# Transformer block with spatial gating, latent attention and routed experts

A Trainium2 kernel in raw Bass, and a series of changes to it. Each change is traced through the code, then its result is given.

The kernel writes one instruction stream per engine and orders them with semaphores: SP loads weights, TensorE multiplies and transposes into eight PSUM banks, ScalarE and VectorE evacuate the banks, and Pool helps to combine the results. After the projections, attention and embedding phases, tokens are routed to E experts, and each of `n_pass` passes runs all experts as a software pipeline. In step j the engines work on neighbouring experts: Pool gathers rows for expert j + 2 and scatters expert j - 1, TensorE transposes expert j + 1, and the hidden product belongs to expert j. Each engine but SP unrolls a prologue, a `Fori` of RING = 4 steps per trip and an epilogue, and `at(b, q, per_expert, c)` turns the pass, trip and step into an absolute semaphore count. Within one engine, `link` on Pool and VectorE pairs an increment with a wait where one instruction needs an earlier one finished.

## The inputs

The reference program's inputs, by name, type and shape:

~~~text
x: float32 [1, 512, 1024]
p: float32 [1, 1, 512, 256]
positions: int32 [1, 512]
g_mix: float32 [1, 1024]
w_in: float32 [1, 1024, 4800]
sgu_ln_g: float32 [1, 1024]
sgu_ln_b: float32 [1, 1024]
sgu_w: float32 [1, 8, 128, 128]
sgu_b: float32 [1, 8, 128]
mla_g_qa: float32 [1, 384]
mla_w_qb: float32 [1, 384, 1536]
mla_g_kva: float32 [1, 256]
mla_w_kvb: float32 [1, 256, 2048]
qk_g_q_nope: float32 [1, 128]
qk_g_k_nope: float32 [1, 128]
qk_g_q_rope: float32 [1, 64]
qk_g_k_rope: float32 [1, 64]
w_o: float32 [1, 1024, 1024]
g_ffn: float32 [1, 1024]
w_router: float32 [1, 1024, 64]
b_router: float32 [1, 64]
w_exp_gate: float32 [1, 64, 1024, 256]
w_exp_up: float32 [1, 64, 1024, 256]
w_exp_down: float32 [1, 64, 256, 1024]
w_sh_gate: float32 [1, 1024, 256]
w_sh_up: float32 [1, 1024, 256]
w_sh_down: float32 [1, 256, 1024]
g_ple_in: float32 [1, 1024]
w_ple_gate: float32 [1, 1024, 1024]
w_ple_proj: float32 [1, 256, 1024]
g_ple_out: float32 [1, 1024]
~~~

## The kernel

This version passes the check below. Parts that the changes do not touch are left out, as marked.

~~~python
import concourse.bass as bass
from concourse import mybir
from contextlib import ExitStack
import numpy as np
def hybrid_block_kernel(nc, a, out):
    F32, BF16 = mybir.dt.float32, mybir.dt.bfloat16
    I32, U32 = mybir.dt.int32, mybir.dt.uint32
    ALU, ACT, AX = mybir.AluOpType, mybir.ActivationFunctionType, mybir.AxisListType
    P = 128
    SEQ, D = a["x"].shape[1], a["x"].shape[2]
    NT, KD = SEQ // P, D // P
    PLE = a["p"].shape[3]
    G = a["sgu_w"].shape[1]
    QL, KVL = a["mla_w_qb"].shape[1], a["mla_w_kvb"].shape[1]
    NOPE, ROPE = a["qk_g_q_nope"].shape[1], a["qk_g_q_rope"].shape[1]
    H = a["mla_w_qb"].shape[2] // (NOPE + ROPE)
    QK, VD, HR = NOPE + ROPE, P, ROPE // 2
    E = a["w_router"].shape[2]
    FF = a["w_exp_gate"].shape[3]
    NG, TOPG, TOPK = 8, 4, 8
    EG = E // NG
    SCALE, ROUTED = float(QK) ** -0.5, 2.5
    EPS, LN_EPS, THETA = 1e-6, 1e-5, 10000.0
    BIG = 1e30
    LAT = QL + KVL + ROPE
    KQ, KKV, KF = QL // P, KVL // P, FF // P
    OFF_U, OFF_V, OFF_LAT, OFF_GA, OFF_GB = 0, D, 2 * D, 2 * D + LAT, 3 * D + LAT
    NA = H * NT
    RING = 4
    WGU, WDN = KD * 2 * FF, KF * D
    WEXP = WGU + WDN
    NPASS_MAX = SEQ // P
    Q_LOOP = (E - 4) // RING
    h2_dram = nc.dram_tensor("h2_rows", (SEQ, D), F32, kind="Internal").ap()
    pn_dram = nc.dram_tensor("ple_rows", (SEQ, D), F32, kind="Internal").ap()
    y_dram = nc.dram_tensor("expert_rows", (SEQ * TOPK, D), F32, kind="Internal").ap()
    ctx = ExitStack()
    with ctx:
        def sb(name, width, dt=F32):
            return ctx.enter_context(nc.sbuf_tensor(name, [P, width], dt))
        def sem(name):
            return ctx.enter_context(nc.semaphore(name))
        def v2(t, at, x, y):
            return t[:, at:at + x * y].rearrange("p (x y) -> p x y", x=x)
        def v3(t, at, x, y, z):
            return t[:, at:at + x * y * z].rearrange("p (x y z) -> p x y z", x=x, y=y)
# ... lines 47 to 50 left out
        V = v3(hT_, 0, NT, H, VD)
# ... lines 52 to 58 left out
        def take(n):
            nonlocal base
            base += n
            return base - n
# ... lines 63 to 97 left out
        YT = TOPK * D
        yt = [arena[:, (t % 3) * YT:(t % 3 + 1) * YT] for t in range(NT)]
        work = sb("work", 3328)
        S_ = [v2(work, i * SEQ, NT, P) for i in range(2)]
# ... lines 102 to 116 left out
        R = sb("R", E * NT * 3)
# ... lines 118 to 124 left out
        NSMALL = 4
# ... lines 126 to 128 left out
        ROWS = [("positions", NT), ("g_mix", KD), ("g_ple_in", KD), ("sgu_b", G), ("mla_g_qa", KQ),
                ("mla_g_kva", KKV), ("qk_g_q_nope", 1), ("qk_g_k_nope", 1)]
        NROW = sum(n for _, n in ROWS)
# ... lines 132 to 160 left out
        MT = work[0:E, 0:SEQ]
        cmp_ = work[:, 964:968]
        addt = sm[:, 176:180]
        bank = [ctx.enter_context(nc.psum_tensor(f"bank{i}", [P, 512], F32)) for i in range(8)]
# ... lines 165 to 171 left out
        tr_done, tr_free = sem("tr_done"), [sem(f"tr_free{i}") for i in range(2)]
        pj_done, pj_free = sem("pj_done"), [sem(f"pj_free{i}") for i in range(4)]
        lat_sq, lat_ms, lat_rt, lat_n = sem("lat_sq"), sem("lat_ms"), sem("lat_rt"), sem("lat_n")
        ang_r, sincos, tables, kp_rot = sem("ang_r"), sem("sincos"), sem("tables"), sem("kp_rot")
# ... lines 176 to 179 left out
        qk_ms, qk_rt, qk_n, q_rot = sem("qk_ms"), sem("qk_rt"), sem("qk_n"), sem("q_rot")
        s_done, nm_ready, exp_done = sem("s_done"), sem("nm_ready"), sem("exp_done")
        pt_done, pt_ready, pv_done = sem("pt_done"), sem("pt_ready"), sem("pv_done")
        o_ready, ya_add = sem("o_ready"), sem("ya_add")
        ple_ms, ple_rt, ple_n = sem("ple_ms"), sem("ple_rt"), sem("ple_n")
        h2_n, h2_st, pn_st = sem("h2_n"), sem("h2_stored"), sem("pn_stored")
        rt_logit, rt_score, m_ready = sem("rt_logit"), sem("rt_score"), sem("m_ready")
        rk_done, ks_done, rank_ready, R_ready, nb_ready = sem("rk_done"), sem("ks_done"), sem("rank_ready"), sem("R_ready"), sem("nb_ready")
        sh_gu, sh_silu, sh_a, sh_at, sh_aT, sh_dn, sh_y = (sem(f"sh_{n}") for n in ("gu", "silu", "a", "at", "aT", "dn", "y"))
        held = sem("held")
        xg_zero = sem("xg_zero")
        w_gu = [sem(f"w_gu{r}") for r in range(RING)]
        w_dn = [sem(f"w_dn{r}") for r in range(RING)]
        sel_ready, tab_done, idx_ready = sem("sel_ready"), sem("tab_done"), sem("idx_ready")
        gath = [sem(f"gathered{i}") for i in range(2)]
        scat = [sem(f"scattered{i}") for i in range(2)]
        xt_done, xta, xtb = sem("xt_done"), sem("xt_evac_a"), sem("xt_evac_b")
        gu_done, silu_done, a_ready, at_done, at_ready = sem("gu_done"), sem("silu_done"), sem("a_ready"), sem("at_done"), sem("at_ready")
        dn_done, yA, yB = sem("dn_done"), sem("y_evac_a"), sem("y_evac_b")
# ... lines 199 to 202 left out
        T_H, T_WSP, T_LAT, T_KPE, T_Q = 0, 2 * NT, 2 * NT + 2, 2 * NT + 2 + KQ + KKV, 2 * NT + 3 + KQ + KKV
        T_K = T_Q + 3 * (H // 2)
        T_M = T_K + H
        T_P = T_M + 2 * NT
        T_H2 = T_P + PLE // P
        T_MT = T_H2 + 2 * NT
        T_H3 = T_MT + 2
        assert T_H3 % 2 == 0 and T_H2 % 2 == 0
        P_SGU, P_Q, P_KV, P_WO, P_PLE = 40, 48, 64, 80, 88
        W_Q, W_KV, W_WO, W_PROJ, W_SHGU, W_SHDN, W_GATE = 10, 14, 18, 20, 21, 22, 23
        def win_at(w):
            return (w % 2) * 4096
        def last_P(w):
            if w < W_Q:
                return 4 * (w + 1)
            if w < W_KV:
                return P_Q + 4 * (w - W_Q + 1)
            if w < W_WO:
                return P_KV + 4 * (w - W_KV + 1)
            return P_WO + 4 * (w - W_WO + 1) if w < W_PROJ else P_PLE + 2 * NT
        def win_count(w):
            return 16 * (w // 2 + 1) + (16 if w % 2 and w >= W_SHGU else 0)
        def step_T(s):
            return T_Q + 3 * (s + 1) if s < 4 else T_K + 2 * (s - 3)
        def at(b, q, per_expert, c):
            val = b * int(E * per_expert) + c if b is not None else c
            return val if q is None else q * int(RING * per_expert) + val
        w_in = a["w_in"][0]
        def bc(row, n):
            return row.rearrange("(o n) -> o n", o=1).broadcast_to([P, n])
        block = ctx.enter_context(nc.Block())
        @block.sync
        def _(sp):
            for t in range(NT):
                sp.dma_start(x[:, t, :], a["x"][0, t * P:(t + 1) * P, :]).then_inc(ld_x[t], 16)
            def free(w):
                if w < W_SHGU:
                    sp.wait_ge(pj_done, last_P(w))
                else:
                    sp.wait_ge(sh_gu if w == W_SHGU else sh_dn, NT)
            def chunk(w, dst, src):
                if w >= 2:
                    free(w - 2)
                sp.dma_start(dst, src).then_inc(win_ready[w % 2], 16)
# ... lines 247 to 264 left out
            def expert(e, r, one=True):
                for g, name in enumerate(("w_exp_gate", "w_exp_up")):
                    src = a[name][0][e] if one else a[name][0][bass.ds(e, 1)].rearrange("o d f -> (o d) f")
                    sp.dma_start(arena[:, r * WEXP + g * KD * FF:r * WEXP + (g + 1) * KD * FF],
                                 src.rearrange("(p k) f -> p (k f)", p=P)).then_inc(w_gu[r], 16)
                src = a["w_exp_down"][0][e] if one else a["w_exp_down"][0][bass.ds(e, 1)].rearrange("o d f -> (o d) f")
                sp.dma_start(arena[:, r * WEXP + WGU:(r + 1) * WEXP],
                             src.rearrange("(p k) f -> p (k f)", p=P)).then_inc(w_dn[r], 16)
# ... lines 273 to 296 left out
            with sp.Fori(1, E // RING) as q:
                for r in range(RING):
                    sp.wait_ge(dn_done, q * RING + (r - RING + 1))
                    expert(q * RING + r, r, one=False)
            sp.wait_ge(nb_ready, 1)
            n_pass = sp.value_load(nb_i, min_val=1, max_val=NPASS_MAX)
            with sp.If(n_pass > 1):
                with sp.Fori(1, n_pass) as b:
                    with sp.Fori(0, E // RING) as q:
                        for r in range(RING):
                            sp.wait_ge(dn_done, b * E + q * RING + (r - RING + 1))
                            expert(q * RING + r, r, one=False)
            for i in range(2):
                sp.wait_ge(scat[i], n_pass * (16 * E // 2))
            for t in range(NT):
                if t == 3:
# ... lines 313 to 322 left out
        def _(pool):
            steps = [0]
            def link(ins):
                steps[0] += 1
                ins.then_inc(pool_step, 1)
                pool.wait_ge(pool_step, steps[0])
# ... lines 329 to 361 left out
            def rotate(src1, src2, tab, dst1, dst2, dup):
                def full(z):
                    return z.unsqueeze(2).broadcast_to([P, NT, 2, HR]) if len(z.shape) == 3 else z
                t1, t2 = rt
                for d, s1, s2, i1, i2, op in ((dst1, src1, src2, 0, 1, ALU.subtract),
                                              (dst2, src2, src1, 2, 3, ALU.add)):
                    pool.tensor_tensor(t1, full(s1), full(tab[i1]), ALU.mult)
                    link(pool.tensor_tensor(t2, full(s2), full(tab[i2]), ALU.mult))
                    last = pool.tensor_tensor(d, t1, t2, op)
                    if d is dst1:
                        link(last)
                return last
            pool.wait_ge(lat_n, 3)
            kr = lat[:, :, QL + KVL:LAT]
            rotate(kr[:, :, 0:HR], kr[:, :, HR:ROPE], tabk,
                   kprot[:, :, :, 0:HR], kprot[:, :, :, HR:ROPE], True).then_inc(kp_rot, 1)
            pool.wait_ge(ld_ln, 32)
            for t in range(NT):
                pool.wait_ge(ln_x, t + 1)
                link(pool.tensor_tensor(vbuf[:, t, :], vbuf[:, t, :], lng, ALU.mult))
                pool.tensor_tensor(vbuf[:, t, :], vbuf[:, t, :], lnb, ALU.add).then_inc(ln_v, 1)
            pool.wait_ge(pj_free[NT - 1], 8)
            for g in range(G):
                pool.wait_ge(pj_free[g % 4], 10 + g // 4 + 1)
                sl = slice(g * P, (g + 1) * P)
                pool.tensor_tensor(ya[:, :, sl], ya[:, :, sl], siga[:, :, sl], ALU.mult).then_inc(ya_g, 1)
            for c in range(4):
# ... lines 389 to 394 left out
                rotate(z[:, :, :, NOPE:NOPE + HR], z[:, :, :, NOPE + HR:QK], tabq,
                       qrot[:, :, :, 0:HR], qrot[:, :, :, HR:ROPE], False).then_inc(q_rot, 1)
            pool.wait_ge(ya_g, G)
            for n in range(NA):
                h, i = divmod(n, NT)
                pool.wait_ge(o_ready, n + 1)
                dst = ya[:, i, h * VD:(h + 1) * VD]
                pool.tensor_tensor(dst, dst, otmp[n % 2], ALU.add).then_inc(ya_add, 1)
            pool.wait_ge(pn_st, 16 * NT)
            pool.memset(ya_[:, 0:2 * D], 0.0).then_inc(xg_zero, 1)
            pool.wait_ge(h2_st, 16 * NT)
            pool.wait_ge(nb_ready, 1)
            n_pass = pool.value_load(nb_i, min_val=1, max_val=NPASS_MAX)
            pool.wait_ge(xg_zero, 1)
            last_token, last_row = pool.to_reg(SEQ - 1), pool.to_reg(SEQ * TOPK - 1)
            def gather(b, q, j):
                pool.wait_ge(idx_ready, at(b, q, 1, j + 1))
                if q is not None or j >= 2:
                    pool.wait_ge(xt_done, at(b, q, 1, j - 1))
                pool.sem_inc(held, 1)
                pool.indirect_dma_start(xg[j % 2], None, h2_dram,
                                        bass.IndirectOffsetOnAxis(idx[j % 4][:, 0:1], 0),
                                        bounds_check=last_token, oob_is_err=False).then_inc(gath[j % 2], 16)
            def scatter(b, q, j):
                pool.wait_ge(yA, at(b, q, 1, j + 1))
                pool.wait_ge(yB, at(b, q, 1, j + 1))
                pool.sem_inc(held, 1)
                pool.indirect_dma_start(y_dram, bass.IndirectOffsetOnAxis(idx[j % 4][:, 1:2], 0),
                                        yo[j % 2], None,
                                        bounds_check=last_row, oob_is_err=False).then_inc(scat[j % 2], 16)
            def step(b, q, j):
                if q is not None or j + 2 < E:
                    gather(b, q, j + 2)
                if q is not None or 1 <= j <= E:
                    scatter(b, q, j - 1)
            with pool.Fori(0, n_pass) as b:
                for j in range(-2, 2):
                    step(b, None, j)
                with pool.Fori(0, Q_LOOP) as q:
                    for j in range(2, 2 + RING):
                        step(b, q, j)
                for j in range(E - 2, E + 1):
                    step(b, None, j)
            for t in range(NT):
                pool.wait_ge(yt_ld[t], 16)
                z = yt[t]
                pool.tensor_tensor(z[:, 6 * D:7 * D], z[:, 6 * D:7 * D], z[:, 7 * D:8 * D], ALU.add).then_inc(yt_add, 1)
        @block.scalar
        def _(act):
            def small(dst, src):
                act.dma_start(dst, src).then_inc(ld_small, 16)
# ... lines 446 to 451 left out
            act.dma_start(wsp, a["sgu_w"][0].rearrange("g i j -> i g j")).then_inc(ld_wsp, 16)
            small(gqr[:, :], bc(a["qk_g_q_rope"][0], ROPE))
            small(gkr[:, :], bc(a["qk_g_k_rope"][0], ROPE))
            small(brt[:, :], bc(a["b_router"][0], E))
            small(wr[:, :], a["w_router"][0].rearrange("(p k) e -> p (k e)", p=P))
            act.dma_start(lng, bc(a["sgu_ln_g"][0], D)).then_inc(ld_ln, 16)
            act.dma_start(lnb, bc(a["sgu_ln_b"][0], D)).then_inc(ld_ln, 16)
            for t in range(NT):
                act.wait_ge(ld_x[t], 16)
                act.activation(hst[t], x[:, t, :], ACT.Square, accum_out=st[0][:, t:t + 1]).then_inc(rms_sq, 1)
                act.wait_ge(rms_ms, t + 1)
                act.activation(st[2][:, t:t + 1], st[1][:, t:t + 1], ACT.Sqrt).then_inc(rms_rt, 1)
            act.wait_ge(ang_r, 2)
            act.activation(ang[5], ang[1], ACT.Sin).then_inc(sincos, 1)
            act.activation(ang[4], ang[3], ACT.Sin).then_inc(sincos, 1)
            for i in range(2):
                T = T_WSP + i
                act.wait_ge(tr_done, T + 1)
                act.activation(wspT[:, 4 * i:4 * i + 4, :], bank[4 + T % 2][:, :].rearrange("p (g i) -> p g i", g=4),
                               ACT.Copy).then_inc(tr_free[T % 2], 1)
            for t in range(NT):
                act.wait_ge(pj_done, t + 1)
                act.activation(lat[:, t, 0:QL], bank[t][:, 0:QL], ACT.Copy)
                act.activation(arena[:, o_latT + t * QL:o_latT + (t + 1) * QL], bank[t][:, 0:QL], ACT.Square,
                               accum_out=ssl[:, t:t + 1]).then_inc(pj_free[t], 1)
            for t in range(NT):
                act.wait_ge(pj_done, NT + t + 1)
                act.activation(lat[:, t, QL:LAT], bank[t][:, 0:KVL + ROPE], ACT.Copy)
                act.activation(arena[:, o_latT + 4 * QL + t * KVL:o_latT + 4 * QL + (t + 1) * KVL], bank[t][:, 0:KVL], ACT.Square, accum_out=ssl[:, NT + t:NT + t + 1])
                act.activation(kpeT[:, t * ROPE:(t + 1) * ROPE], bank[t][:, KVL:KVL + ROPE], ACT.Square,
                               accum_out=ssl[:, 2 * NT + t:2 * NT + t + 1]).then_inc(pj_free[t], 1)
            act.wait_ge(lat_ms, 3)
            act.activation(ssl, msl, ACT.Sqrt).then_inc(lat_rt, 1)
            for w in range(2, 6):
                for t in range(NT):
                    act.wait_ge(pj_done, 4 * w + t + 1)
                    c = w % 2
                    dst = (ya if w < 4 else vbuf)[:, t, c * 512:(c + 1) * 512]
                    act.activation(dst, bank[t][:, :], ACT.Gelu_apprx_tanh).then_inc(pj_free[t], 1)
            act.wait_ge(ln_ms, NT)
            act.activation(st[4], st[3], ACT.Sqrt).then_inc(ln_rt, 1)
            for w in range(6, 10):
                for t in range(NT):
                    act.wait_ge(pj_done, 4 * w + t + 1)
                    if w == 8 and t == 0:
                        act.wait_ge(tr_done, T_WSP)
                    c = w % 2
                    dst = (siga if w < 8 else sigb)[:, t, c * 512:(c + 1) * 512]
                    act.activation(dst, bank[t][:, :], ACT.Sigmoid).then_inc(pj_free[t], 1)
            for k in range(KQ + KKV + 1):
                T = T_LAT + k
# ... lines 503 to 506 left out
                else:
                    act.activation(kpeT, bank[4 + T % 2][:, :], ACT.Copy).then_inc(tr_free[T % 2], 1)
            for s in range(9):
                if s < 8:
                    for t in range(NT):
# ... lines 512 to 521 left out
                        if s < 4:
                            src = b_[:, 0:2 * QK].rearrange("p (h d) -> p h d", h=2)
                            act.activation(qc[s % 2][:, t], src, ACT.Copy)
                            act.activation(sqc[:, t], src, ACT.Square).then_inc(pj_free[n % 4], 1)
                        else:
                            src = b_[:, :].rearrange("p (h d) -> p h d", h=2)
                            c = s - 4
                            act.activation(qc[s % 2][:, t, :, 0:NOPE], src[:, :, 0:NOPE], ACT.Copy)
                            act.activation(sqc[:, t, :, 0:NOPE], src[:, :, 0:NOPE], ACT.Square)
                            act.activation(V[:, t, 2 * c:2 * c + 2, :], src[:, :, NOPE:], ACT.Copy).then_inc(pj_free[n % 4], 1)
                if 1 <= s <= 4:
                    c = s - 1
                    for h in range(2):
                        T = T_Q + 3 * c + h
# ... lines 536 to 541 left out
            for s in range(NA + 1):
                if s < NA:
                    i = s % NT
                    W = (i + 1) * P
# ... lines 546 to 548 left out
                    act.activation(probs[s % 2][:, 0:W], bank[s % 2][:, 0:W], ACT.Exp, bias=nm[:, s % 4:s % 4 + 1],
                                   accum_out=rs[:, s % 4:s % 4 + 1]).then_inc(exp_done, 1)
                if s >= 1:
                    n = s - 1
                    W = (n % NT + 1) * P
# ... lines 554 to 562 left out
            for k in range(PLE // P):
                T = T_P + k
                act.wait_ge(tr_done, T + 1)
                act.activation(pT[:, k, :], bank[4 + T % 2][:, :], ACT.Copy).then_inc(tr_free[T % 2], 1)
            for t in range(NT):
                act.wait_ge(pj_free[t], P_PLE // 4)
                act.activation(h2s[t], x[:, t, :], ACT.Square, accum_out=st[0][:, t:t + 1]).then_inc(rms_sq, 1)
            act.wait_ge(rms_ms, NT + 1)
            act.activation(st[2], st[1], ACT.Sqrt).then_inc(rms_rt, 1)
            for n in range(2 * NT):
                t, half = divmod(n, 2)
                act.wait_ge(pj_done, P_PLE + n + 1)
                if n == 0:
                    act.wait_ge(tr_done, T_P)
                b_ = bank[(P_PLE + n) % 4]
                act.activation(ya[:, t, half * 512:(half + 1) * 512], b_[:, :], ACT.Copy)
                act.activation(work[:, (0, 512, 2 * D, 2 * D + 512)[n % 4]:][:, 0:512], b_[:, :], ACT.Square, accum_out=ssl[:, n:n + 1]).then_inc(pj_free[(P_PLE + n) % 4], 1)
            act.wait_ge(ple_ms, 1)
            act.activation(st[6], st[5], ACT.Sqrt).then_inc(ple_rt, 1)
            for t in range(NT):
                act.wait_ge(h2_n, t + 1)
                act.dma_start(h2_dram[t * P:(t + 1) * P, :], h2s[t]).then_inc(h2_st, 16)
            for T in range(T_H2, T_H2 + 2 * NT, 2):
                t = (T - T_H2) // 2
                act.wait_ge(tr_done, T + 1)
                act.activation(hT[:, 0:4, t * P:(t + 1) * P], bank[4][:, :].rearrange("p (k q) -> p k q", k=4),
# ... lines 589 to 609 left out
            def step(b, q, j):
                free = q is None
                if not free or 0 <= j < E:
                    act.wait_ge(gu_done, at(b, q, 1, j + 1))
                    if not free or j >= 1:
                        act.wait_ge(a_ready, at(b, q, 1, j))
                    act.activation(sg, bank[2 + j % 2][:, 0:FF], ACT.Silu).then_inc(silu_done, 1)
                if not free or 1 <= j <= E:
                    n = j - 1
                    act.wait_ge(at_done, at(b, q, 1, n + 1))
                    if not free or n >= 2:
                        act.wait_ge(dn_done, at(b, q, 1, n - 1))
                    act.activation(aT[n % 2], bank[4][:, 0:FF].rearrange("p (k q) -> p k q", k=KF),
                                   ACT.Copy).then_inc(at_ready, 1)
                if not free or 0 <= j + 1 < E:
                    act.wait_ge(xt_done, at(b, q, 1, j + 2))
                    act.activation(xgT[:, 0:4, :], bank[0][:, :].rearrange("p (k q) -> p k q", k=4),
                                   ACT.Copy).then_inc(xta, 1)
                if not free or 1 <= j <= E:
                    n = j - 1
                    act.wait_ge(dn_done, at(b, q, 1, n + 1))
                    if not free or n >= 2:
                        act.wait_ge(scat[n % 2], at(b, q, 8, 16 * (n // 2)))
                    act.activation(yo[n % 2][:, 0:512], bank[6][:, :], ACT.Copy).then_inc(yA, 1)
            with act.Fori(0, n_pass) as b:
                for i in range(2):
                    act.wait_ge(scat[i], b * (16 * E // 2))
                for j in range(-1, 2):
                    step(b, None, j)
                with act.Fori(0, Q_LOOP) as q:
                    for j in range(2, 2 + RING):
                        step(b, q, j)
                for j in range(E - 2, E + 1):
                    step(b, None, j)
            def gate(t):
                for half in range(2):
                    act.wait_ge(g_done, 2 * t + half + 1)
                    if t >= 1:
                        act.wait_ge(g_x, 2 * (t - 1) + half + 1)
                    act.activation(gt[:, half * 512:(half + 1) * 512], bank[2 * (t % 2) + half][:, :],
                                   ACT.Sigmoid).then_inc(g_sig, 1)
            for t in range(NT):
                act.wait_ge(yt_red, t + 1)
                if t >= 2:
                    act.wait_ge(tr_done, T_H3 + 2 * (t - 1))
                act.activation(h3[t % 2], x[:, t, :], ACT.Square, accum_out=st[0][:, t:t + 1]).then_inc(f_sq, 1)
                act.wait_ge(f_ms, t + 1)
                act.activation(st[2][:, t:t + 1], st[1][:, t:t + 1], ACT.Sqrt).then_inc(f_rt, 1)
# ... lines 658 to 661 left out
        def _(dve):
            steps = [0]
            def link(ins):
                steps[0] += 1
                ins.then_inc(dve_step, 1)
                dve.wait_ge(dve_step, steps[0])
            def mean(dst, src, n, eps):
                return dve.tensor_scalar(dst, src, 1.0 / n, eps, ALU.mult, ALU.add)
            def rep(z, shape, axis):
                return z.unsqueeze(axis).broadcast_to(shape)
            def half_T(T):
                return bank[4 + T % 2][:, :].rearrange("p (k q) -> p k q", k=4)
# ... lines 674 to 678 left out
            def h_evac(t):
                for half in range(2):
                    T = T_H + 2 * t + half
                    dve.wait_ge(tr_done, T + 1)
                    dve.tensor_tensor(hT[:, 4 * half:4 * half + 4, t * P:(t + 1) * P], half_T(T),
                                      rep(gmix[:, 4 * half:4 * half + 4], [P, 4, P], 2), ALU.mult).then_inc(tr_free[T % 2], 1)
# ... lines 685 to 693 left out
            TWO_PI = 2 * np.pi
# ... lines 695 to 697 left out
            MAGIC, PI = 12582912.0, 3.1415925
# ... lines 699 to 708 left out
            link(dve.tensor_scalar(gqk, gqk, SCALE, None, ALU.mult))
            dve.wait_ge(pj_free[NT - 1], 2)
            for i, n in enumerate((QL, KVL, ROPE)):
                mean(msl[:, i * NT:(i + 1) * NT], ssl[:, i * NT:(i + 1) * NT], n, EPS).then_inc(lat_ms, 1)
            dve.wait_ge(lat_rt, 1)
            link(dve.reciprocal(msl, ssl))
# ... lines 715 to 717 left out
            for t in range(NT):
                dve.wait_ge(pj_free[t], 6)
                dve.bn_stats(bst[t % 2][:, 0:6], vbuf[:, t, 0:512])
                link(dve.bn_stats(bst[t % 2][:, 6:12], vbuf[:, t, 512:1024]))
# ... lines 722 to 728 left out
            for g in range(G):
# ... lines 730 to 732 left out
                dve.scalar_tensor_tensor(dst, bank[n % 4][:, :].rearrange("p (t c) -> p t c", t=NT),
                                         bsp[:, g:g + 1], dst, ALU.add, ALU.mult).then_inc(pj_free[n % 4], 1)
            for s in range(9):
                if s < 8:
                    dve.wait_ge(pj_free[3], (P_Q + 4 * s) // 4 + 1)
                    sq = sqc.rearrange("p t h d -> p (t h) d")
                    if s < 4:
# ... lines 740 to 744 left out
                if 1 <= s <= 4:
                    T = T_Q + 3 * (s - 1) + 2
                    dve.wait_ge(tr_done, T + 1)
                    dve.tensor_copy(qrT[:, s - 1, :], bank[4 + T % 2][:, :]).then_inc(tr_free[T % 2], 1)
                elif s >= 5:
                    if s == 5:
                        dve.wait_ge(ya_g, G)
                    for h in range(2):
                        T = T_K + 2 * (s - 5) + h
# ... lines 754 to 764 left out
            for s in range(NA + 2):
                if s < NA:
                    W = (s % NT + 1) * P
# ... lines 768 to 783 left out
            for c in range(2):
                for t in range(NT):
                    n = P_WO + 4 * c + t
                    dve.wait_ge(pj_done, n + 1)
                    dst = x[:, t, c * 512:(c + 1) * 512]
                    dve.tensor_tensor(dst, dst, bank[n % 4][:, :], ALU.add).then_inc(pj_free[n % 4], 1)
            dve.wait_ge(rms_sq, 2 * NT)
            mean(st[1], st[0], D, EPS).then_inc(rms_ms, 1)
# ... lines 792 to 794 left out
            def by_block(z):
                return z.rearrange("q (p k) -> q p k", k=KD)
            for t in range(NT):
                dve.scalar_tensor_tensor(h2s[t].rearrange("q (k p) -> q p k", k=KD), by_block(x[:, t, :]),
                                         st[3][:, t:t + 1], by_block(gffn), ALU.mult, ALU.mult).then_inc(h2_n, 1)
            dve.wait_ge(pj_free[3], P_PLE // 4 + 2)
            link(dve.tensor_reduce(st[4], v2(sm, 76, NT, 2), AX.X, ALU.add))
            mean(st[5], st[4], D, EPS).then_inc(ple_ms, 1)
# ... lines 803 to 848 left out
            def sh_hidden(m):
                dve.wait_ge(sh_silu, m + 1)
                if m >= 2:
                    dve.wait_ge(sh_at, m - 1)
                hidden(m, None).then_inc(sh_a, 1)
            def hidden(j, w):
                dst = a_[j % 2].rearrange("q k p -> q p k")
                up = bank[2 + j % 2][:, FF:2 * FF].rearrange("q (p k) -> q p k", k=KF)
                s_ = sg.rearrange("q (p k) -> q p k", k=KF)
                if w is None:
                    return dve.tensor_tensor(dst, s_, up, ALU.mult)
                return dve.scalar_tensor_tensor(dst, s_, w, up, ALU.mult, ALU.mult)
            def sh_out(m):
                dve.wait_ge(sh_dn, m + 1)
                for half in range(2):
                    dst = x[:, m, half * 512:(half + 1) * 512]
                    last = dve.tensor_tensor(dst, dst, bank[6 + half][:, :], ALU.add)
                last.then_inc(sh_y, 1)
            sh_hidden(0)
            sh_hidden(1)
            for i in range(2):
                T = T_MT + i
# ... lines 871 to 896 left out
            def select(b, q, j):
                if q is not None or j >= 2:
                    dve.wait_ge(tab_done, at(b, q, 1, j - 1))
                e = j if q is None else q * RING + j
                r_ = rank[:, e, :] if q is None else rank[:, bass.ds(e, 1), :].rearrange("p o t -> p (o t)")
                dve.tensor_tensor(S_[j % 2], rep(r_, [P, NT, P], 2),
                                  iota[:, bass.ds(b * P, P)].unsqueeze(1).broadcast_to([P, NT, P]),
                                  ALU.is_equal).then_inc(sel_ready, 1)
            def step(b, q, j):
                free = q is None
                if not free or j + 2 < E:
                    n = j + 2
                    select(b, q, n)
                    dve.wait_ge(tab_done, at(b, q, 1, n + 1))
                    if not free or n >= 4:
                        dve.wait_ge(scat[n % 2], at(b, q, 8, 16 * (n // 2 - 1)))
                    dve.tensor_copy(wt[n % 4], bank[5][:, 2:3])
                    dve.tensor_tensor(idx[n % 4][:, :], bank[5][:, 0:2], addc, ALU.add).then_inc(idx_ready, 1)
                if not free or 0 <= j < E:
                    dve.wait_ge(silu_done, at(b, q, 1, j + 1))
                    if not free or j >= 2:
                        dve.wait_ge(at_done, at(b, q, 1, j - 1))
                    dve.wait_ge(idx_ready, at(b, q, 1, j + 1))
                    hidden(j, wt[j % 4]).then_inc(a_ready, 1)
                if not free or 0 <= j + 1 < E:
                    dve.wait_ge(xt_done, at(b, q, 1, j + 2))
                    dve.tensor_copy(xgT[:, 4:8, :], bank[1][:, :].rearrange("p (k q) -> p k q", k=4)).then_inc(xtb, 1)
                if not free or 1 <= j <= E:
                    n = j - 1
                    dve.wait_ge(dn_done, at(b, q, 1, n + 1))
                    if not free or n >= 2:
                        dve.wait_ge(scat[n % 2], at(b, q, 8, 16 * (n // 2)))
                    dve.tensor_copy(yo[n % 2][:, 512:1024], bank[7][:, :]).then_inc(yB, 1)
            with dve.Fori(0, n_pass) as b:
                for i in range(2):
                    dve.wait_ge(scat[i], b * (16 * E // 2))
                for j in range(-2, 2):
                    step(b, None, j)
                with dve.Fori(0, Q_LOOP) as q:
                    for j in range(2, 2 + RING):
                        step(b, q, j)
                for j in range(E - 2, E + 1):
                    step(b, None, j)
            def gated(t):
                for half in range(2):
                    dve.wait_ge(g_sig, 2 * t + half + 1)
                    sl = slice(half * 512, (half + 1) * 512)
                    link(dve.tensor_tensor(gt[:, sl], gt[:, sl], ya[:, t, sl], ALU.mult))
                    dve.tensor_tensor(x[:, t, sl], x[:, t, sl], gt[:, sl], ALU.add).then_inc(g_x, 1)
            dve.wait_ge(pn_ld, 16)
            for t in range(NT):
# ... lines 948 to 958 left out
                for half in range(2):
                    T = T_H3 + 2 * t + half
# ... lines 961 to 967 left out
        def _(pe):
            def transposes(T, srcs, rows=P):
                if T >= 2:
                    pe.wait_ge(tr_free[T % 2], T // 2)
                for i, src in enumerate(srcs):
                    last = pe.transpose(bank[4 + T % 2][0:rows, i * P:(i + 1) * P], src, ident[:, :])
                last.then_inc(tr_done, 1)
            def project(n, pairs, width):
                if n >= 4:
                    pe.wait_ge(pj_free[n % 4], n // 4)
                for i, (l, r) in enumerate(pairs):
                    last = pe.matmul(bank[n % 4][:, 0:width], l, r, start=(i == 0), stop=(i == len(pairs) - 1))
                return last
            def blocks(z, half):
                return [z[:, k * P:(k + 1) * P] for k in range(4 * half, 4 * half + 4)]
            def tok(t):
                return slice(t * P, (t + 1) * P)
# ... lines 985 to 996 left out
            def z_chunk(slot, width, free, ready):
                pe.wait_ge(win_ready[slot], ready)
                rhs = v2(win, win_at(slot), KD, width)
                for t in range(NT):
                    if free is not None:
                        pe.wait_ge(pj_free[t], free)
                    for k in range(KD):
                        last = pe.matmul(bank[t][:, 0:width], hT[:, k, tok(t)], rhs[:, k, :],
                                         start=(k == 0), stop=(k == KD - 1))
                    last.then_inc(pj_done, 1)
# ... lines 1007 to 1043 left out
            for i in range(4):
                pe.wait_ge(pj_free[i], P_WO // 4)
            for i in range(2):
                pe.wait_ge(tr_free[i], T_M // 2)
            for s in range(NA + 2):
                if s < NA:
# ... lines 1050 to 1056 left out
                    pe.matmul(b_[:, 0:W], qrT[r0:r0 + ROPE, h // 2, tok(i)], kpeT[r0:r0 + ROPE, 0:W],
                              start=False, stop=True).then_inc(s_done, 1)
                if 1 <= s <= NA:
                    n = s - 1
# ... lines 1061 to 1113 left out
            for i in range(4):
                pe.wait_ge(pj_free[i], P_PLE // 4 + 2)
            pe.wait_ge(win_ready[1], win_count(W_SHGU))
            shgu = win[:, win_at(1):win_at(1) + WGU].rearrange("p (g k f) -> p k g f", g=2, k=KD)
            shdn = v2(win, win_at(0), KF, D)
            def gate_up(bk, xT, w):
                for k in range(KD):
                    last = pe.matmul(bk[:, :], xT[:, k, :], w[:, k], start=(k == 0), stop=(k == KD - 1))
                return last
            def hidden_T(a_buf):
                for k in range(KF):
                    last = pe.transpose(bank[4][:, k * P:(k + 1) * P], a_buf[:, k, :], ident[:, :])
                return last
            def down(aT_buf, w):
                for half in range(2):
                    for k in range(KF):
                        last = pe.matmul(bank[6 + half][:, :], aT_buf[:, k, :], w[:, k, half * 512:(half + 1) * 512],
                                         start=(k == 0), stop=(k == KF - 1))
                return last
            for m in range(NT + 2):
# ... lines 1134 to 1137 left out
                if m == 2:
                    pe.wait_ge(m_ready, 1)
                    pe.wait_ge(sh_aT, 1)
                    for i in range(2):
                        T = T_MT + i
# ... lines 1143 to 1178 left out
            def step(b, q, j):
                free = q is None
                if not free or j + 2 < E:
                    n = j + 2
                    pe.wait_ge(sel_ready, at(b, q, 1, n + 1))
                    if not free or n >= 1:
                        pe.wait_ge(idx_ready, at(b, q, 1, n))
                    for t in range(NT):
                        r_ = Rv[:, n, t, :] if free else Rv[:, bass.ds(q * RING + n, 1), t, :].rearrange("p o c -> p (o c)")
                        last = pe.matmul(bank[5][:, 0:3], S_[n % 2][:, t, :], r_, start=(t == 0), stop=(t == NT - 1))
                    last.then_inc(tab_done, 1)
                if not free or 0 <= j < E:
                    pe.wait_ge(w_gu[j % RING], at(b, q, 8, 32 * (j // RING + 1)))
                    pe.wait_ge(xta, at(b, q, 1, j + 1))
                    pe.wait_ge(xtb, at(b, q, 1, j + 1))
                    if not free or j >= 2:
                        pe.wait_ge(a_ready, at(b, q, 1, j - 1))
                    gate_up(bank[2 + j % 2], xgT, wgu[j % RING]).then_inc(gu_done, 1)
                if not free or 1 <= j <= E:
                    n = j - 1
                    pe.wait_ge(a_ready, at(b, q, 1, n + 1))
                    if not free or n >= 1:
                        pe.wait_ge(at_ready, at(b, q, 1, n))
                    hidden_T(a_[n % 2]).then_inc(at_done, 1)
                if not free or 0 <= j + 1 < E:
                    n = j + 1
                    pe.wait_ge(gath[n % 2], at(b, q, 8, 16 * (n // 2 + 1)))
                    if not free or n >= 1:
                        pe.wait_ge(xta, at(b, q, 1, n))
                        pe.wait_ge(xtb, at(b, q, 1, n))
                    for k in range(KD):
                        last = pe.transpose(bank[k // 4][:, (k % 4) * P:(k % 4 + 1) * P], xg[n % 2][:, k * P:(k + 1) * P],
                                            ident[:, :])
                    last.then_inc(xt_done, 1)
                if not free or 1 <= j <= E:
                    n = j - 1
                    pe.wait_ge(at_ready, at(b, q, 1, n + 1))
                    pe.wait_ge(w_dn[n % RING], at(b, q, 4, 16 * (n // RING + 1)))
                    if not free or n >= 1:
                        pe.wait_ge(yA, at(b, q, 1, n))
                        pe.wait_ge(yB, at(b, q, 1, n))
                    down(aT[n % 2], wdn[n % RING]).then_inc(dn_done, 1)
            with pe.Fori(0, n_pass) as b:
                for i in range(2):
                    pe.wait_ge(scat[i], b * (16 * E // 2))
                for j in range(-2, 2):
                    step(b, None, j)
                with pe.Fori(0, Q_LOOP) as q:
                    for j in range(2, 2 + RING):
                        step(b, q, j)
                for j in range(E - 2, E + 1):
                    step(b, None, j)
            def h3_T(t):
                pe.wait_ge(f_h3, t + 1)
                for half in range(2):
                    transposes(T_H3 + 2 * t + half, blocks(h3[t % 2], half))
            h3_T(0)
            for t in range(NT):
                for i in range(2):
                    pe.wait_ge(tr_free[i], T_H3 // 2 + t + 1)
                for half in range(2):
# ... lines 1240 to 1247 left out
                    last.then_inc(g_done, 1)
                    if half == 0 and t + 1 < NT:
                        h3_T(t + 1)
_INS = ["x", "p", "positions", "g_mix", "w_in", "sgu_ln_g", "sgu_ln_b", "sgu_w", "sgu_b", "mla_g_qa", "mla_w_qb",
# ... lines 1252 to 1254 left out
def kernel(**inputs):
# ... lines 1256 to 1259 left out
    for name in _INS:
        v = np.ascontiguousarray(inputs[name])
        arrays["in_" + name] = v
        aps[name] = nc.dram_tensor("in_" + name, v.shape, mybir.dt.from_np(v.dtype), kind="ExternalInput").ap()
    out = nc.dram_tensor("out_0", arrays["in_x"].shape, mybir.dt.float32, kind="ExternalOutput").ap()
# ... lines 1265 to 1268 left out
~~~

## The check

Each version is built for the chip and then run in the instruction-level simulator with its race detector on. The run must end, and the outputs must be finite and agree with the reference within bounds. A version can fail by a data race (a PSUM bank conflict among them), a semaphore race, a deadlock, NaN or inf, wrong values, a read of memory that it has not written, or a refusal by the build. The simulator fills memory that was never written with NaN and refuses most reads of bytes that still belong to an earlier tile.

## Change 1, to the kernel above

~~~diff
--- before.py
+++ after.py
@@ -428,12 +428,12 @@
                 if q is not None or 1 <= j <= E:
                     scatter(b, q, j - 1)
             with pool.Fori(0, n_pass) as b:
-                for j in range(-2, 2):
+                for j in range(-2, 1):
                     step(b, None, j)
                 with pool.Fori(0, Q_LOOP) as q:
-                    for j in range(2, 2 + RING):
+                    for j in range(1, 1 + RING):
                         step(b, q, j)
-                for j in range(E - 2, E + 1):
+                for j in range(E - 3, E + 1):
                     step(b, None, j)
             for t in range(NT):
                 pool.wait_ge(yt_ld[t], 16)
@@ -472,13 +472,13 @@
             for t in range(NT):
                 act.wait_ge(pj_done, t + 1)
                 act.activation(lat[:, t, 0:QL], bank[t][:, 0:QL], ACT.Copy)
-                act.activation(arena[:, o_latT + t * QL:o_latT + (t + 1) * QL], bank[t][:, 0:QL], ACT.Square,
+                act.activation(bank[t][:, 0:QL], bank[t][:, 0:QL], ACT.Square,
                                accum_out=ssl[:, t:t + 1]).then_inc(pj_free[t], 1)
             for t in range(NT):
                 act.wait_ge(pj_done, NT + t + 1)
                 act.activation(lat[:, t, QL:LAT], bank[t][:, 0:KVL + ROPE], ACT.Copy)
-                act.activation(arena[:, o_latT + 4 * QL + t * KVL:o_latT + 4 * QL + (t + 1) * KVL], bank[t][:, 0:KVL], ACT.Square, accum_out=ssl[:, NT + t:NT + t + 1])
-                act.activation(kpeT[:, t * ROPE:(t + 1) * ROPE], bank[t][:, KVL:KVL + ROPE], ACT.Square,
+                act.activation(bank[t][:, 0:KVL], bank[t][:, 0:KVL], ACT.Square, accum_out=ssl[:, NT + t:NT + t + 1])
+                act.activation(bank[t][:, KVL:KVL + ROPE], bank[t][:, KVL:KVL + ROPE], ACT.Square,
                                accum_out=ssl[:, 2 * NT + t:2 * NT + t + 1]).then_inc(pj_free[t], 1)
             act.wait_ge(lat_ms, 3)
             act.activation(ssl, msl, ACT.Sqrt).then_inc(lat_rt, 1)
~~~

The Pool expert loop is re-split so its Fori body starts at step 1, and the latent Square activations write back into bank[t] instead of arena and kpeT. Two things are to be checked: whether Pool's step still issues each gather and scatter once under matching at(...) thresholds, and whether each in-place Square changes only bank[t] columns that no later read needs.

Pool runs steps -2 to 0, then (E - 4)/4 trips of j = 1 to 4, which are steps 1 to E - 4, then E - 3 to E. Gathers j + 2 cover experts 0 to E - 1 and scatters j - 1 cover 0 to E - 1, each once. `at` adds 4 per trip, so the counts stay absolute, and j % 2 and j % 4 are unmoved. This place holds.

In the first latent loop Copy and Square cover the same QL columns, so the Square's own read stands over every element the Copy read. In the second, the Copy reads `bank[t][:, 0:KVL + ROPE]` and the next Square writes only `bank[t][:, 0:KVL]`. The Copy has no `then_inc`, and no wait lies between the two. ScalarE's back-to-back ACTIVATEs overlap (the Trainium skill, ScalarE: Activation LUTs), so at t = 0 the write to bank 0 races with the Copy's read.

The Square over the ROPE columns repeats the fault one instruction later. A chip's pipeline takes elements in queue order, so the reads would precede these writes there; the detector's rule is broken.

Verdict: it fails with a data race.

Result: the version failed with a data race.

~~~text
RaceCondition: Single-core race (core 0)
WRITE(bank0) without proper synchronization with prior op READ(bank0) which is Activation instruction #36, but this WRITE is only synchronized with Activation instructions through #29.
Prior Instruction I-692 : ACT Activation wait:S[pj_done]>=5 out=[dt.float32@arena_set+17280:[[24576, 128], [1, 320]]] in=[dt.float32@bank0_set:[[512, 128], [1, 320]], 0, 1, 0] func=ActivationFunctionType.Copy 
Current Instruction I-693 : ACT Activation out=[dt.float32@bank0_set:[[512, 128], [1, 256]], dt.float32@small_set+80:[[200, 128], [1, 1]]] in=[dt.float32@bank0_set:[[512, 128], [1, 256]], 0, 1, 0] func=ActivationFunctionType.Square 
~~~

## Change 2, to the kernel above

~~~diff
--- before.py
+++ after.py
@@ -186,7 +186,6 @@
         rt_logit, rt_score, m_ready = sem("rt_logit"), sem("rt_score"), sem("m_ready")
         rk_done, ks_done, rank_ready, R_ready, nb_ready = sem("rk_done"), sem("ks_done"), sem("rank_ready"), sem("R_ready"), sem("nb_ready")
         sh_gu, sh_silu, sh_a, sh_at, sh_aT, sh_dn, sh_y = (sem(f"sh_{n}") for n in ("gu", "silu", "a", "at", "aT", "dn", "y"))
-        held = sem("held")
         xg_zero = sem("xg_zero")
         w_gu = [sem(f"w_gu{r}") for r in range(RING)]
         w_dn = [sem(f"w_dn{r}") for r in range(RING)]
@@ -406,34 +405,31 @@
             pool.wait_ge(nb_ready, 1)
             n_pass = pool.value_load(nb_i, min_val=1, max_val=NPASS_MAX)
             pool.wait_ge(xg_zero, 1)
-            last_token, last_row = pool.to_reg(SEQ - 1), pool.to_reg(SEQ * TOPK - 1)
             def gather(b, q, j):
                 pool.wait_ge(idx_ready, at(b, q, 1, j + 1))
                 if q is not None or j >= 2:
                     pool.wait_ge(xt_done, at(b, q, 1, j - 1))
-                pool.sem_inc(held, 1)
                 pool.indirect_dma_start(xg[j % 2], None, h2_dram,
                                         bass.IndirectOffsetOnAxis(idx[j % 4][:, 0:1], 0),
-                                        bounds_check=last_token, oob_is_err=False).then_inc(gath[j % 2], 16)
+                                        bounds_check=SEQ - 1, oob_is_err=False).then_inc(gath[j % 2], 16)
             def scatter(b, q, j):
                 pool.wait_ge(yA, at(b, q, 1, j + 1))
                 pool.wait_ge(yB, at(b, q, 1, j + 1))
-                pool.sem_inc(held, 1)
                 pool.indirect_dma_start(y_dram, bass.IndirectOffsetOnAxis(idx[j % 4][:, 1:2], 0),
                                         yo[j % 2], None,
-                                        bounds_check=last_row, oob_is_err=False).then_inc(scat[j % 2], 16)
+                                        bounds_check=SEQ * TOPK - 1, oob_is_err=False).then_inc(scat[j % 2], 16)
             def step(b, q, j):
                 if q is not None or j + 2 < E:
                     gather(b, q, j + 2)
                 if q is not None or 1 <= j <= E:
                     scatter(b, q, j - 1)
             with pool.Fori(0, n_pass) as b:
-                for j in range(-2, 2):
+                for j in range(-2, 1):
                     step(b, None, j)
                 with pool.Fori(0, Q_LOOP) as q:
-                    for j in range(2, 2 + RING):
+                    for j in range(1, 1 + RING):
                         step(b, q, j)
-                for j in range(E - 2, E + 1):
+                for j in range(E - 3, E + 1):
                     step(b, None, j)
             for t in range(NT):
                 pool.wait_ge(yt_ld[t], 16)
@@ -469,10 +465,11 @@
                 act.wait_ge(tr_done, T + 1)
                 act.activation(wspT[:, 4 * i:4 * i + 4, :], bank[4 + T % 2][:, :].rearrange("p (g i) -> p g i", g=4),
                                ACT.Copy).then_inc(tr_free[T % 2], 1)
+            junk = arena[:, o_latT:o_latT + 512]
             for t in range(NT):
                 act.wait_ge(pj_done, t + 1)
                 act.activation(lat[:, t, 0:QL], bank[t][:, 0:QL], ACT.Copy)
-                act.activation(arena[:, o_latT + t * QL:o_latT + (t + 1) * QL], bank[t][:, 0:QL], ACT.Square,
+                act.activation(junk[:, 0:QL], bank[t][:, 0:QL], ACT.Square,
                                accum_out=ssl[:, t:t + 1]).then_inc(pj_free[t], 1)
             for t in range(NT):
                 act.wait_ge(pj_done, NT + t + 1)
@@ -634,12 +631,12 @@
             with act.Fori(0, n_pass) as b:
                 for i in range(2):
                     act.wait_ge(scat[i], b * (16 * E // 2))
-                for j in range(-1, 2):
+                for j in range(-1, 1):
                     step(b, None, j)
                 with act.Fori(0, Q_LOOP) as q:
-                    for j in range(2, 2 + RING):
+                    for j in range(1, 1 + RING):
                         step(b, q, j)
-                for j in range(E - 2, E + 1):
+                for j in range(E - 3, E + 1):
                     step(b, None, j)
             def gate(t):
                 for half in range(2):
@@ -918,7 +915,7 @@
                         dve.wait_ge(at_done, at(b, q, 1, j - 1))
                     dve.wait_ge(idx_ready, at(b, q, 1, j + 1))
                     hidden(j, wt[j % 4]).then_inc(a_ready, 1)
-                if not free or 0 <= j + 1 < E:
+                if not free or j + 1 < E:
                     dve.wait_ge(xt_done, at(b, q, 1, j + 2))
                     dve.tensor_copy(xgT[:, 4:8, :], bank[1][:, :].rearrange("p (k q) -> p k q", k=4)).then_inc(xtb, 1)
                 if not free or 1 <= j <= E:
@@ -930,12 +927,12 @@
             with dve.Fori(0, n_pass) as b:
                 for i in range(2):
                     dve.wait_ge(scat[i], b * (16 * E // 2))
-                for j in range(-2, 2):
+                for j in range(-2, 1):
                     step(b, None, j)
                 with dve.Fori(0, Q_LOOP) as q:
-                    for j in range(2, 2 + RING):
+                    for j in range(1, 1 + RING):
                         step(b, q, j)
-                for j in range(E - 2, E + 1):
+                for j in range(E - 3, E + 1):
                     step(b, None, j)
             def gated(t):
                 for half in range(2):
@@ -1200,7 +1197,7 @@
                     if not free or n >= 1:
                         pe.wait_ge(at_ready, at(b, q, 1, n))
                     hidden_T(a_[n % 2]).then_inc(at_done, 1)
-                if not free or 0 <= j + 1 < E:
+                if not free or j + 1 < E and j + 1 >= 0:
                     n = j + 1
                     pe.wait_ge(gath[n % 2], at(b, q, 8, 16 * (n // 2 + 1)))
                     if not free or n >= 1:
@@ -1221,12 +1218,12 @@
             with pe.Fori(0, n_pass) as b:
                 for i in range(2):
                     pe.wait_ge(scat[i], b * (16 * E // 2))
-                for j in range(-2, 2):
+                for j in range(-2, 1):
                     step(b, None, j)
                 with pe.Fori(0, Q_LOOP) as q:
-                    for j in range(2, 2 + RING):
+                    for j in range(1, 1 + RING):
                         step(b, q, j)
-                for j in range(E - 2, E + 1):
+                for j in range(E - 3, E + 1):
                     step(b, None, j)
             def h3_T(t):
                 pe.wait_ge(f_h3, t + 1)
~~~

The expert loops of Pool, ScalarE, VectorE and TensorE are re-split to start at step 1, two step guards are rewritten, held is removed, bounds become integers, and one Square loop writes to junk. Two things are to be checked: whether ScalarE's dn_done thresholds from at(b, q, 1, n - 1) are valid throughout the Fori, and whether VectorE increments xtb exactly once per expert.

ScalarE's first `Fori` step is now j = 1, so n = 0, and with q set the guard `not free or n >= 2` is true. The threshold `at(b, q, 1, n - 1)` is then b * E - 1, which is -1 in the first pass. At that point `aT[0]` has no reader in this pass, so no count of downs is needed there. Later steps ask for n - 1 downs, as they should.

VectorE's guard `j + 1 < E` is true at j = -2. The block under it waits only for `xt_done` at b * E, copies `bank[1]` and raises `xtb`. That is E + 1 increments per pass, so `gate_up` of expert 0 can pass on the stray one. This is a fault, but VectorE reaches it only after `dve.wait_ge(pj_free[NT - 1], 2)`, beyond the first latent loop.

In that loop four Squares write `junk[:, 0:QL]`. The wait between them counts `pj_done`, TensorE's work, and no wait covers the previous Square, so Square 1 races with Square 0 on `arena`. That race alone would not harm a chip's sums, since each t has its own `accum_out` column.

Verdict: it fails with a data race.

Result: the version failed with a data race.

~~~text
RaceCondition: Single-core race (core 0)
WRITE(arena) without proper synchronization with prior op WRITE(arena) which is Activation instruction #29, but this WRITE is only synchronized with Activation instructions through #23.
Prior Instruction I-693 : ACT Activation out=[dt.float32@arena_set+14336:[[24576, 128], [1, 384]], dt.float32@small_set+76:[[200, 128], [1, 1]]] in=[dt.float32@bank0_set:[[512, 128], [1, 384]], 0, 1, 0] func=ActivationFunctionType.Square  update:S[pj_free0]++1
Current Instruction I-696 : ACT Activation out=[dt.float32@arena_set+14336:[[24576, 128], [1, 384]], dt.float32@small_set+77:[[200, 128], [1, 1]]] in=[dt.float32@bank1_set:[[512, 128], [1, 384]], 0, 1, 0] func=ActivationFunctionType.Square  update:S[pj_free1]++1
~~~

## Change 3, to the kernel above

~~~diff
--- before.py
+++ after.py
@@ -411,29 +411,27 @@
                 pool.wait_ge(idx_ready, at(b, q, 1, j + 1))
                 if q is not None or j >= 2:
                     pool.wait_ge(xt_done, at(b, q, 1, j - 1))
-                pool.sem_inc(held, 1)
                 pool.indirect_dma_start(xg[j % 2], None, h2_dram,
                                         bass.IndirectOffsetOnAxis(idx[j % 4][:, 0:1], 0),
-                                        bounds_check=last_token, oob_is_err=False).then_inc(gath[j % 2], 16)
+                                        bounds_check=SEQ - 1, oob_is_err=False).then_inc(gath[j % 2], 16)
             def scatter(b, q, j):
                 pool.wait_ge(yA, at(b, q, 1, j + 1))
                 pool.wait_ge(yB, at(b, q, 1, j + 1))
-                pool.sem_inc(held, 1)
                 pool.indirect_dma_start(y_dram, bass.IndirectOffsetOnAxis(idx[j % 4][:, 1:2], 0),
                                         yo[j % 2], None,
-                                        bounds_check=last_row, oob_is_err=False).then_inc(scat[j % 2], 16)
+                                        bounds_check=SEQ * TOPK - 1, oob_is_err=False).then_inc(scat[j % 2], 16)
             def step(b, q, j):
                 if q is not None or j + 2 < E:
                     gather(b, q, j + 2)
                 if q is not None or 1 <= j <= E:
                     scatter(b, q, j - 1)
             with pool.Fori(0, n_pass) as b:
-                for j in range(-2, 2):
+                for j in range(-2, 1):
                     step(b, None, j)
                 with pool.Fori(0, Q_LOOP) as q:
-                    for j in range(2, 2 + RING):
+                    for j in range(1, 1 + RING):
                         step(b, q, j)
-                for j in range(E - 2, E + 1):
+                for j in range(E - 3, E + 1):
                     step(b, None, j)
             for t in range(NT):
                 pool.wait_ge(yt_ld[t], 16)
~~~

Pool's gather and scatter drop their increments of held and take integer bounds_check values, and Pool's expert loop is re-split so its Fori body starts at step 1. Two things are to be checked: whether each indirect_dma_start is still held back by the waits printed before it, and whether every expert is gathered and scattered once under at(...) thresholds that match the other engines.

In `gather` the wait for `idx_ready` at j + 1 still stands before the DMA, so `idx[j % 4]` is written, and the wait for `xt_done` at j - 1 means expert j - 2 has left `xg[j % 2]`. In `scatter` the waits for `yA` and `yB` at j + 1 cover both halves of `yo[j % 2]`. The Trainium skill (DMA: Bandwidth & Descriptors) states that a DMA's semaphore wait happens on the issuing sequencer before dispatch, so these waits hold each DMA back without the increment of `held`, for which no printed line waits. `SEQ - 1` and `SEQ * TOPK - 1` are the numbers the two registers held.

Pool runs steps -2 to 0, then (E - 4)/4 trips of j = 1 to 4, which are steps 1 to E - 4, then E - 3 to E. Gathers take experts 0 to 2, 3 to E - 2 and E - 1; scatters take 0 to E - 5 and E - 4 to E - 1. `at` adds 4 per trip, so the first `Fori` step waits for `xt_done` at 2 and `yA` at 1, absolute counts the other engines reach. Slots modulo 2 and 4 are unmoved by 4q, so each expert is moved once, in order.

Verdict: it passes the check.

Result: the version passed the check.
